# Small expert items: the evacuation of the w3 rows from PSUM moves from the scalar engine to the vector engine

A Trainium2 kernel in raw Bass, reviewed for correctness before it was run.

## The reference

~~~python
import jax, jax.numpy as jnp
from jax import lax
import numpy as np
D_MODEL = 1024
BATCH = 1
SEQ = 256
DEPTH = 2
D_A = 512
CONV_WIDTH = 3
H_B = 4
DK_B = 128
DV_B = 128
D_BK = H_B * DK_B
D_BV = H_B * DV_B
HGRN_CHUNK = 16
G_C = 4
GC_CH = 128
D_C = G_C * GC_CH
SGU_CHUNK = 128
D_FF = 2816
N_EXPERTS = 8
TOP_K = 2
D_FF_EXPERT = 2816
N_DENSE = (DEPTH + 1) // 2
N_MOE = DEPTH // 2
N_IN = 3 * D_A + 2 * D_BK + 2 * D_BV + 2 * D_C + 3 * D_MODEL
EPS = 1e-6
LB_FLOOR = 1e-30
kernel_name = "hybrid_conv_hgrn2_gmlp_moe_adaln"
def rmsnorm(x, w):
    xf = x.astype(jnp.float32)
    y = xf * lax.rsqrt(jnp.mean(xf * xf, axis=-1, keepdims=True) + EPS)
    return (y * w.astype(jnp.float32)).astype(x.dtype)
def short_conv_mixer(gate_b, gate_c, h, conv_w):
    z = gate_c * h
    seq = z.shape[1]
    zp = jnp.pad(z, ((0, 0), (CONV_WIDTH - 1, 0), (0, 0)))
    y = conv_w[0] * zp[:, CONV_WIDTH - 1:CONV_WIDTH - 1 + seq]
    for k in range(1, CONV_WIDTH):
        y = y + conv_w[k] * zp[:, CONV_WIDTH - 1 - k:CONV_WIDTH - 1 - k + seq]
    return gate_b * y
def hgrn2_mixer(q, f_raw, i, g, lb, norm_w):
    bsz, seq, _ = q.shape
    nc = seq // HGRN_CHUNK
    f32 = jnp.float32
    fr = f_raw.astype(f32)
    lb = lb.astype(f32)
    log_f = jnp.logaddexp(jnp.log(jnp.maximum(lb, LB_FLOOR)), jnp.log1p(-lb) + jax.nn.log_sigmoid(fr))
    k = (1.0 - lb) * jax.nn.sigmoid(-fr)
    qf = jax.nn.silu(q.astype(f32))
    v = i.astype(f32)
    def to_chunks(t, d):
        return t.reshape(bsz, nc, HGRN_CHUNK, H_B, d).transpose(1, 0, 3, 2, 4)
    xs = (to_chunks(qf, DK_B), to_chunks(k, DK_B), to_chunks(v, DV_B), to_chunks(log_f, DK_B))
    causal = jnp.tril(jnp.ones((HGRN_CHUNK, HGRN_CHUNK), dtype=bool))[:, :, None]
    def chunk_step(state, inp):
        qc, kc, vc, lc = inp
        b = jnp.cumsum(lc, axis=2)
        diff = b[:, :, :, None, :] - b[:, :, None, :, :]
        decay = jnp.where(causal, jnp.exp(jnp.where(causal, diff, 0.0)), 0.0)
        scores = jnp.einsum('bhtd,bhsd,bhtsd->bhts', qc, kc, decay)
        o = (jnp.einsum('bhts,bhsv->bhtv', scores, vc)
             + jnp.einsum('bhtd,bhdv->bhtv', qc * jnp.exp(b), state))
        b_last = b[:, :, -1:, :]
        new_state = (jnp.exp(b_last[:, :, 0, :])[..., None] * state
                     + jnp.einsum('bhsd,bhsv->bhdv', kc * jnp.exp(b_last - b), vc))
        return new_state, o
    state0 = jnp.zeros((bsz, H_B, DK_B, DV_B), f32)
    _, o = lax.scan(chunk_step, state0, xs)
    o = o.transpose(1, 0, 3, 2, 4).reshape(bsz, seq, H_B, DV_B)
    o = o * lax.rsqrt(jnp.mean(o * o, axis=-1, keepdims=True) + EPS) * norm_w.astype(f32).reshape(H_B, DV_B)
    o = o.reshape(bsz, seq, D_BV) * jax.nn.silu(g.astype(f32))
    return o.astype(q.dtype)
def chunked_sgu(u, v, norm_w, w_s, b_s):
    bsz, seq, _ = u.shape
    v = rmsnorm(v, norm_w)
    vg = v.reshape(bsz, seq // SGU_CHUNK, SGU_CHUNK, G_C, GC_CH)
    tril = jnp.tril(jnp.ones((SGU_CHUNK, SGU_CHUNK), dtype=w_s.dtype))
    mixed = jnp.einsum('gts,bnsgc->bntgc', w_s * tril, vg) + b_s.T[None, None, :, :, None]
    return u * mixed.reshape(bsz, seq, D_C)
def hybrid_mixer(h, lb, w_in, conv_w, hgrn_norm_w, sgu_norm_w, sgu_w, sgu_b, w_br_a, w_br_b, w_br_c, w_o):
    sizes = (D_A, D_A, D_A, D_BK, D_BK, D_BV, D_BV, D_C, D_C, D_MODEL, D_MODEL, D_MODEL)
    split_idx = np.cumsum(sizes)[:-1].tolist()
    proj = h @ w_in
    (a_b, a_c, a_h, b_q, b_f, b_i, b_g, c_u, c_v, gate_a, gate_b, gate_c) = jnp.split(proj, split_idx, axis=-1)
    y_a = short_conv_mixer(a_b, a_c, a_h, conv_w) @ w_br_a
    y_b = hgrn2_mixer(b_q, b_f, b_i, b_g, lb, hgrn_norm_w) @ w_br_b
    y_c = chunked_sgu(c_u, c_v, sgu_norm_w, sgu_w, sgu_b) @ w_br_c
    merged = jax.nn.sigmoid(gate_a) * y_a + jax.nn.sigmoid(gate_b) * y_b + jax.nn.sigmoid(gate_c) * y_c
    return merged @ w_o
def swiglu(h, w1, w3, w2):
    return (jax.nn.silu(h @ w1) * (h @ w3)) @ w2
def moe_swiglu(h, router_w, router_b, w1, w3, w2):
    logits = (h @ router_w).astype(jnp.float32) + router_b.astype(jnp.float32)
    top_v, top_i = lax.top_k(logits, TOP_K)
    top_p = jax.nn.softmax(top_v, axis=-1)
    gates = jnp.sum(jax.nn.one_hot(top_i, N_EXPERTS, dtype=jnp.float32) * top_p[..., None], axis=-2)
    gates = gates.astype(h.dtype)
    out = jnp.zeros_like(h)
    for e in range(N_EXPERTS):
        out = out + gates[..., e:e + 1] * swiglu(h, w1[e], w3[e], w2[e])
    return out
def setup_inputs(seed: int = 0) -> dict:
    key = jax.random.key(seed)
    ks = jax.random.split(key, 32)
    f32 = jnp.float32
    def nrm(k, shape, scale):
        return jax.random.normal(k, shape, f32) * scale
    return {
        "x": nrm(ks[0], (BATCH, SEQ, D_MODEL), 1.0),
        "c": nrm(ks[1], (BATCH, D_MODEL), 1.0),
        "ada_w": nrm(ks[2], (DEPTH, D_MODEL, 6 * D_MODEL), D_MODEL ** -0.5),
        "ada_b": nrm(ks[3], (DEPTH, 6 * D_MODEL), 0.02),
        "norm_mix_w": 1.0 + nrm(ks[4], (DEPTH, D_MODEL), 0.02),
        "norm_ffn_w": 1.0 + nrm(ks[5], (DEPTH, D_MODEL), 0.02),
        "w_in": nrm(ks[6], (DEPTH, D_MODEL, N_IN), D_MODEL ** -0.5),
        "conv_w": nrm(ks[7], (DEPTH, CONV_WIDTH, D_A), CONV_WIDTH ** -0.5),
        "hgrn_lb_logits": nrm(ks[8], (DEPTH, D_BK), 0.5),
        "hgrn_norm_w": 1.0 + nrm(ks[9], (DEPTH, D_BV), 0.02),
        "sgu_norm_w": 1.0 + nrm(ks[10], (DEPTH, D_C), 0.02),
        "sgu_w": nrm(ks[11], (DEPTH, G_C, SGU_CHUNK, SGU_CHUNK), SGU_CHUNK ** -0.5),
        "sgu_b": 1.0 + nrm(ks[12], (DEPTH, G_C, SGU_CHUNK), 0.1),
        "w_br_a": nrm(ks[13], (DEPTH, D_A, D_MODEL), D_A ** -0.5),
        "w_br_b": nrm(ks[14], (DEPTH, D_BV, D_MODEL), D_BV ** -0.5),
        "w_br_c": nrm(ks[15], (DEPTH, D_C, D_MODEL), D_C ** -0.5),
        "w_o": nrm(ks[16], (DEPTH, D_MODEL, D_MODEL), D_MODEL ** -0.5),
        "ffn_w1": nrm(ks[17], (N_DENSE, D_MODEL, D_FF), D_MODEL ** -0.5),
        "ffn_w3": nrm(ks[18], (N_DENSE, D_MODEL, D_FF), D_MODEL ** -0.5),
        "ffn_w2": nrm(ks[19], (N_DENSE, D_FF, D_MODEL), D_FF ** -0.5),
        "moe_router_w": nrm(ks[20], (N_MOE, D_MODEL, N_EXPERTS), D_MODEL ** -0.5),
        "moe_router_b": nrm(ks[21], (N_MOE, N_EXPERTS), 0.01),
        "moe_w1": nrm(ks[22], (N_MOE, N_EXPERTS, D_MODEL, D_FF_EXPERT), D_MODEL ** -0.5),
        "moe_w3": nrm(ks[23], (N_MOE, N_EXPERTS, D_MODEL, D_FF_EXPERT), D_MODEL ** -0.5),
        "moe_w2": nrm(ks[24], (N_MOE, N_EXPERTS, D_FF_EXPERT, D_MODEL), D_FF_EXPERT ** -0.5),
        "final_norm_w": 1.0 + nrm(ks[25], (D_MODEL,), 0.02),
    }
def reference(x, c, ada_w, ada_b, norm_mix_w, norm_ffn_w, w_in, conv_w, hgrn_lb_logits, hgrn_norm_w,
              sgu_norm_w, sgu_w, sgu_b, w_br_a, w_br_b, w_br_c, w_o, ffn_w1, ffn_w3, ffn_w2,
              moe_router_w, moe_router_b, moe_w1, moe_w3, moe_w2, final_norm_w):
    p = jax.nn.softmax(hgrn_lb_logits.astype(jnp.float32), axis=0)
    lb_all = jnp.clip(jnp.cumsum(p, axis=0) - p[0:1], 0.0, 1.0)
    c_act = jax.nn.silu(c)
    for l in range(DEPTH):
        mod = (c_act @ ada_w[l] + ada_b[l])[:, None, :]
        sh1, sc1, g1, sh2, sc2, g2 = jnp.split(mod, 6, axis=-1)
        h = rmsnorm(x, norm_mix_w[l]) * (1.0 + sc1) + sh1
        x = x + g1 * hybrid_mixer(h, lb_all[l], w_in[l], conv_w[l], hgrn_norm_w[l], sgu_norm_w[l], sgu_w[l],
                                  sgu_b[l], w_br_a[l], w_br_b[l], w_br_c[l], w_o[l])
        h = rmsnorm(x, norm_ffn_w[l]) * (1.0 + sc2) + sh2
        j = l // 2
        if l % 2 == 0:
            ffn = swiglu(h, ffn_w1[j], ffn_w3[j], ffn_w2[j])
        else:
            ffn = moe_swiglu(h, moe_router_w[j], moe_router_b[j], moe_w1[j], moe_w3[j], moe_w2[j])
        x = x + g2 * ffn
    return rmsnorm(x, final_norm_w)
_drawn_inputs = setup_inputs
def setup_inputs(seed=0):
    import zlib
    import numpy as np
    out = dict(_drawn_inputs(seed))
    spreads = {}
    factors = {'hgrn_lb_logits': 3.821,
     'hgrn_norm_w': 14.009,
     'sgu_norm_w': 17.71,
     'moe_router_b': 33.455,
     'final_norm_w': 7.944,
     'norm_ffn_w': 3.29}
    for name, (base, spread) in spreads.items():
        noise = np.random.default_rng([zlib.crc32(name.encode()), seed]).standard_normal(out[name].shape)
        drawn = base * np.exp(spread * noise) if base else spread * noise
        out[name] = __import__('jax').numpy.asarray(drawn.astype(out[name].dtype))
    for name, factor in factors.items():
        out[name] = (out[name] * factor).astype(out[name].dtype)
    return out
~~~

## The kernel before

This version passed the check below.

Parts that the change does not touch are left out, as marked.

~~~python
from contextlib import ExitStack
import concourse.bass as bass
from concourse import mybir
P = 128
F32 = mybir.dt.float32
F32R = mybir.dt.float32r
I32 = mybir.dt.int32
U32 = mybir.dt.uint32
U8 = mybir.dt.uint8
ALU = mybir.AluOpType
ACT = mybir.ActivationFunctionType
AX_X = mybir.AxisListType.X
T = 256
TT = T // P
D = 1024
KD = D // P
HB = 4
FF = 2816
NF = FF // P
NE = 8
DEPTH = 2
EPS = 1e-6
LB_FLOOR = 1e-30
NLEV = 9
CAP = 128
SMALL = CAP // 2
KINDS = "BSSBSSBB"
FIXED = NE - 1
SLOT_RANKS = [NE - 1, 0, 1, 4, 2, 3, 5, 6]
JEX = -(-T // CAP) - 1
REX = 4
assert JEX == 1 and KINDS.count("S") == 4 and [r < 4 for r in SLOT_RANKS] == [k == "S" for k in KINDS]
MAXI = NE + REX
XROWS = CAP + -(-MAXI * CAP // P) * P
YFIRST = (NE - 1) * CAP
YROWS = YFIRST + -(-((MAXI - NE + 1) * CAP + 1) // P) * P
ZERO_BLOCKS = [("y", r, P) for r in range(YFIRST, YROWS, P)] + [("x", r, P) for r in range(CAP, XROWS, P)] \
    + [("y", i * CAP + SMALL, CAP - SMALL) for i, kind in enumerate(KINDS) if kind == "S"]
COLS = {n: 512 * c for c, n in enumerate(["ab", "ac", "ah", "q", "f", "i", "g", "u", "v"])}
GATE0 = {"a": 4608, "b": 5632, "c": 6656}
NO_LEVEL = [("f", 0), ("f", 1), ("q", 0), ("q", 1), ("i", 1)]
HEAD_GROUPS = ["f", "q", "ab", "ac", "ah", "i", "v", "u", "g"]
BRANCHES = ["a", "c", "b"]
WO_ORDER = [(0, 0), (1, 0), (0, 1), (1, 1), (2, 0), (2, 1), (3, 0), (3, 1)]
ADA_B, LB_ROW, NA_ROWS = 0, 96, 104
NMIX, NFFN, CONV, HNW, SNW, NB_ROWS = 0, 16, 32, 56, 64, 72
PIECE = 1024
GROUPS = [list(range(4 * g, min(4 * g + 4, NF))) for g in range(-(-NF // 4))]
WIDE_ROWS = [0, 1]
TAIL, MIXED = 4, 5
HID = 2 * KD * len(WIDE_ROWS) + KD + KD // 2
NPC = HID + NF
MIXED0 = HID - KD // 2
RAW = 11
SPL = 6
AHEAD = SPL - 1
assert NPC % RAW == 0 and NPC % SPL == 0 and NPC % 3 == 0
NADA = 6 * DEPTH
START = [(s, h, p) for h in range(2) for s in (1, 0) for p in range(4)]
DIRECT = [(1, 0, 2), (0, 0, 2)]
PRODUCTS = [piece for piece in START if piece not in DIRECT]
START_GROUPS = HEAD_GROUPS[:2]
START_UNITS = [(0, g, j) for g in START_GROUPS for j in range(2)]
ADA_ORDER = [0, 1, 2, 3, 4, 5, 6, 7, 11, 8, 9, 10]
FFN_ADA = [5, 6, 7]
DOWN_ADA = [11]
NORM_SUMS = [7, 6, 11]
LAST_ROWS = 3
BANKWISE = NF - LAST_ROWS
DOWN_TAKE = [int(f % 2 == 0 and f < 2 * KD) for f in range(NF)]
assert sum(DOWN_TAKE) == KD * len(DOWN_ADA)
FFN_TAKE = [3, 3, 2] * 3 + [0, 0]
assert sum(FFN_TAKE) == KD * len(FFN_ADA)
FFN_SUM_AT = next(p for p in range(NF // 2) if sum(FFN_TAKE[:p + 1]) >= KD) + 1
G_W1 = [8, 8, 24, 24, 36, 44]
G_END = [16, 16, 32, 32, 40, 44]
TURN_AT = {20: (0, 1), 36: (2, 3), HID: (4,)}
TURNED = [20, 20, 36, 36, HID]
ROUTE_AT = [8, 14, 20, 26, 34]
GATHER_AT = HID + 8
SMALL_TURN = {20: 0, 23: 1, 36: 2, 39: 3, 44: 4, 47: 5}
SMALL_ROWS1 = [12, 13, 28, 29, 42, 48]
SMALL_ROWS3 = [20, 21, 36, 37, 44, 48]
SMALL_SILU = [25, 28, 41, 44, 49, 52]
SMALL_HIGH = [28, 31, 44, 47, 52, 55]
SMALL_LOW = [29, 32, 45, 48, 53, 56]
FINAL = [[slice(0, D)], [slice(0, D // 2), slice(D // 2, D)]]
LAST_TURN = 2
FILL_NORM, FILL_LOGITS = 6, 2
FILL_X, FILL_SCALE, FILL_SUM, FILL_SHIFT, FILL_CHUNK = 6, 5, 4, 3, 6
FILL_LOWER = 11
def unit_plan():
    plan = [("c", "D")] + [(("x", j), "A") for j in range(4)] + [(("vec", 0), "A")]
    for l in range(DEPTH):
        for g in HEAD_GROUPS:
            plan += [((l, g, j), "A" if g in ("f", "ab", "ac", "i", "u") else "D") for j in range(2)]
            if l == 0 and g == "q":
                plan += [(("wt", 0), "D"), (("wt", 1), "D")]
        for b in BRANCHES:
            for hh in range(2):
                plan += [((l, "gate" + b, 2 * hh + tt), "A") for tt in range(TT)]
                plan += [((l, "y" + b, 2 * hh + tt), "D") for tt in range(TT)]
        plan += [((l, "wo", j), "D") for j in range(4)]
        if l == 0:
            plan += [(("ffn", j), "D") for j in range(NF)] + [(("mod", s), "D") for s in NORM_SUMS]
    plan += [(("xtok", j), "A") for j in range(3)] + [("logits", "D")]
    plan += [(("htok", j), "A") for j in range(4)] + [(("xtok", 3), "A"), ("rank", "D")]
    plan += [(("g2", j), "A") for j in range(2)]
    return plan
def event_plan():
    plan = []
    for l in range(DEPTH):
        if l == 0:
            plan += [((0, "norm1"), "A"), (("half", 0), "D"), (("half", 1), "D")]
        else:
            plan += [((1, "norm1"), "A")]
# ... lines 117 to 125 left out
UNITS = unit_plan()
EVENTS = event_plan()
UNIT_AT = {k: n for n, (k, _) in enumerate(UNITS)}
EVENT_AT = {k: n for n, (k, _) in enumerate(EVENTS)}
# ... lines 130 to 148 left out
SIGNAL, NSPLIT = unit_signals()
# ... lines 150 to 201 left out
PIECES = dense_pieces()
RAW0 = len(PIECES)
SPLIT_POS = [pos for pos, p in enumerate(PIECES) if p[0] == "split"]
ADA_POS = [pos for pos, p in enumerate(PIECES) if p[0][0] in ("ada", "start")]
MOD_POS = [pos for pos, p in enumerate(PIECES) if p[0][0] == "mod"]
START_ADA = len(PRODUCTS)
WHOLE_AT = {len(START) // 2 - 1 + (0, 2, 4, 6)[n]: [n] for n in range(4)}
WIDE = 64
MORE_AT = len(START) + 3
ADA_DONE = {s: START_ADA + KD * n for n, s in enumerate(s for s in ADA_ORDER if s != 1)}
FFN_END = SIGNAL["ffn", NF - 1][2]
FILL_FROM = FFN_END - 10
ZERO_AT = {SPLIT_POS[FILL_FROM + 2 * n]: b for n, b in enumerate(ZERO_BLOCKS)}
# ... lines 215 to 217 left out
def program(nc, x, c, ada_w, ada_b, norm_mix_w, norm_ffn_w, w_in, conv_w, lb_logits, hgrn_norm_w,
            sgu_norm_w, sgu_w, sgu_b, w_br_a, w_br_b, w_br_c, w_o, ffn_w1, ffn_w3, ffn_w2,
            router_w, router_b, moe_w1, moe_w3, moe_w2, final_norm_w, out):
    W_BR = {"a": w_br_a, "b": w_br_b, "c": w_br_c}
    with ExitStack() as ctx:
        def sb(name, shape, dt=F32):
            return ctx.enter_context(nc.sbuf_tensor(name, shape, dt))
        def sem(name):
            return ctx.enter_context(nc.semaphore(name))
        psU = [ctx.enter_context(nc.psum_tensor(f"psU{i}", [P, 512], F32)) for i in range(4)]
        psA = [ctx.enter_context(nc.psum_tensor(f"psA{i}", [P, 512], F32)) for i in range(4)]
        T_BANKS = [psA[2 * (EVENT_AT["gather0"] % 2) + j] for j in range(2)]
        Y_BANKS = [psA[2 * ((EVENT_AT["gather0"] + 1) % 2) + j] for j in range(2)]
# ... lines 231 to 233 left out
        with ExitStack() as dense:
            hS = dense.enter_context(nc.sbuf_tensor("hS", [P, 2, KD, T], F32R))
            merged = dense.enter_context(nc.sbuf_tensor("merged", [P, KD, T], F32))
# ... lines 237 to 242 left out
        with ExitStack() as ffn:
            hid_hi = ffn.enter_context(nc.sbuf_tensor("hid_hi", [P, NF + 2, T], F32R))
            hid_16 = ffn.enter_context(nc.sbuf_tensor("hid_16", [P, 16, T], F32R))
# ... lines 246 to 285 left out
        FB, KB, QB, GB, QT, KT, ITOK, AB, AC, AH = (work[:, j, :] for j in range(10))
        VTOK, UB, GS, YB, OSQ, OSD = AB, AC, KB, FB, KT, QT
# ... lines 288 to 315 left out
        xrows = nc.dram_tensor("token_rows", (XROWS, D), F32, kind="Internal").ap()
        yrows = nc.dram_tensor("expert_rows", (YROWS, D), F32, kind="Internal").ap()
# ... lines 318 to 423 left out
        def _(sp):
# ... lines 425 to 481 left out
            def first_pieces(i, e):
                for n, (k, src) in enumerate(item_sources(e)[:RAW]):
                    lower(src)
                    sp.wait_ge(s_lo, (i - 1) * NPC + (NSPLIT + NPC - RAW + n + 1))
                    load_piece(n, k, src)
            def other_pieces(i, e):
                for n, (k, src) in list(enumerate(item_sources(e)))[RAW:]:
                    lower(src)
                    sp.wait_ge(s_lo, i * NPC + (NSPLIT + n - RAW + 1))
                    load_piece(n, k, src)
            for n, (k, src) in enumerate(item_sources(0)[:RAW]):
# ... lines 493 to 579 left out
        def _(pe):
# ... lines 581 to 604 left out
            PASSES = ((0, 0), (0, 1), (1, 0))
# ... lines 606 to 786 left out
            def mixer(l):
# ... lines 788 to 838 left out
                for j, q in WO_ORDER:
# ... lines 840 to 842 left out
                    for m in range(2):
# ... lines 844 to 846 left out
                        for kk in range(4):
                            if j == 0 and m == 0:
                                chunk_m(4 * q + kk)
                            last = tile(wo[j][:, m * T:(m + 1) * T], w, 4 * q + kk, kk * 256 + m * P,
                                        q == 0 and m == 0 and kk == 0, q == 1 and kk == 3)
                    last.then_inc(s_used, 1)
                stat_sum(stat, 2 * l)
                ada_sum(6 * l + 4, scale)
                stat_pair(stat, 2 * l + 2, 3)
                ada_sum(6 * l + 3)
            def dense_ffn():
                for pair in range(NF // 2):
                    banks = [open_unit(("ffn", 2 * pair + m)) for m in range(2)]
                    for which in range(2):
                        for q in range(2):
# ... lines 862 to 867 left out
                            for m, kk in order:
# ... lines 869 to 871 left out
                                last = tile(banks[m][:, which * T:(which + 1) * T], w, k, kk * 256 + m * P,
                                            k == 0, k == KD - 1)
                            last.then_inc(s_used, 1)
                    if pair == FFN_SUM_AT:
                        ada_sum(FFN_ADA[0])
# ... lines 877 to 889 left out
                for f in range(BANKWISE):
                    pe.wait_ge(s_flo, f + 1)
                    w = next_split()
                    down(f, w, range(KD)).then_inc(s_used, 1)
                pe.wait_ge(s_flo, NF)
                ws = [next_split() for _ in range(BANKWISE, NF)]
                for j in range(4):
                    if j == 3:
                        stat, _ = open_event((1, "norm1"))
                    for f, w in zip(range(BANKWISE, NF), ws):
                        if j == 3:
                            down(f, w, (6,))
                            last = down(f, w, (7,))
                            last.then_inc(s_used if f < NF - 1 else s_ev, 1)
                        else:
                            last = down(f, w, (2 * j, 2 * j + 1))
# ... lines 906 to 908 left out
                ada_sum(NORM_SUMS[0], scale, range(5))
                stat_sum(stat, 1).then_inc(s_used, 1)
                stat_pair(stat, 3, 3)
                ada_sum(NORM_SUMS[0], scale, range(5, KD))
# ... lines 913 to 1007 left out
            def item(i, small, next_small):
                passes = ((0, 0), (0, 1)) if small else ((0, 0), (0, 1), (1, 0))
                def piece(n, stationary, outs):
                    pe.wait_ge(s_lo, i * NPC + (NSPLIT + n + 1))
                    for xs, ws in passes:
                        for o, k, cols, first, end in outs:
                            last = mm(o, stationary(xs, k), split[:, (NSPLIT + n) % SPL, ws, cols],
                                      first and (xs, ws) == passes[0], end and (xs, ws) == passes[-1])
                    last.then_inc(s_used, 1)
                def turn(g):
                    pe.wait_ge(s_hrow, i * len(GROUPS) + (g + 1))
                    if g >= 2:
                        pe.wait_ge(s_hlo, i * len(GROUPS) + (g - 1))
                    for m in range(len(GROUPS[g])):
                        last = pe.transpose(T_BANKS[g % 2][:, m * CAP:(m + 1) * CAP],
                                            sig[0:CAP, 2 + g % 2, m * P:(m + 1) * P], ident[0:CAP, 0:CAP])
                    last.then_inc(s_turn, 1)
                def turn_halves(g):
                    pe.wait_ge(s_silu, i * len(GROUPS) + (g + 1))
                    pe.wait_ge(s_hrow, i * len(GROUPS) + (g + 1))
                    if g >= 2:
                        pe.wait_ge(s_hlo, i * len(GROUPS) + (g - 1))
                    for which in range(2):
                        for m in range(len(GROUPS[g])):
                            col = which * 4 * SMALL + m * SMALL
                            last = mm(T_BANKS[g % 2][:, col:col + SMALL], sig[:, 2 * which + g % 2, m * P:(m + 1) * P],
                                      twice, True, True)
                    last.then_inc(s_turn, 1)
                def turns(n):
                    if small and n in SMALL_TURN:
# ... lines 1038 to 1044 left out
                for r in WIDE_ROWS:
                    for which in range(2):
                        if r:
                            pe.wait_ge(s_hrow if which else s_silu, i * len(GROUPS) + 2)
                        for k in range(KD):
                            if (r, which) == (0, 0) and k % 4 == 0:
# ... lines 1051 to 1055 left out
                for which in range(2):
                    pe.wait_ge(s_hrow if which else s_silu, i * len(GROUPS) + 3)
                    for q in range(KD // 2):
                        turns(n)
                        piece(n, tokens, [(psU[2 * which][0:CAP, :], 2 * q + kk, slice(kk * 512, (kk + 1) * 512),
                                           q == 0 and kk == 0, q == KD // 2 - 1 and kk == 1) for kk in range(2)])
                        n += 1
                pe.wait_ge(s_hrow, i * len(GROUPS) + 4)
                for q in range(KD // 2):
                    piece(n, tokens, [(psU[3][0:CAP, :], 2 * q + kk, slice(kk * 512, (kk + 1) * 512),
# ... lines 1066 to 1070 left out
                for f in range(NF):
# ... lines 1072 to 1075 left out
                    if n == GATHER_AT:
                        pe.wait_ge(s_xld, (i + 1) * 16)
                        turn_tokens(psU[0:2], next_small).then_inc(s_gath, 1)
                    if f % 4 == 0:
                        pe.wait_ge(s_hlo, i * len(GROUPS) + (f // 4 + 1))
# ... lines 1081 to 1091 left out
            pe.wait_ge(s_lastg, 2)
            turn_gates(psU[0]).then_inc(s_gate, 1)
            pe.wait_ge(s_gate, 2)
            pe.wait_ge(s_yfirst, n_items)
# ... lines 1096 to 1100 left out
        def _(act):
# ... lines 1102 to 1107 left out
            def high_parts(upto):
                for n in range(split_now[0], min(upto, NSPLIT)):
                    pos = SPLIT_POS[n]
                    act.wait_ge(s_raw[pos % RAW], 16 * (pos // RAW + 1))
                    if n >= SPL:
                        act.wait_ge(s_used, n - SPL + 1)
                    copy(split[:, n % SPL, 0, :], raw[:, pos % RAW, :]).then_inc(s_hi, 1)
                split_now[0] = max(split_now[0], min(upto, NSPLIT))
            def unit(key):
# ... lines 1117 to 1122 left out
                if used:
                    high_parts(upto)
                act.wait_ge(s_used if kind == "used" else s_unit, count)
                return psU[UNIT_AT[key] % 4]
            def event(key):
                n = EVENT_AT[key]
                act.wait_ge(s_ev, n + 1)
                return psA[2 * (n % 2)], psA[2 * (n % 2) + 1]
            def copy(o, i):
                return act.activation(o, i, ACT.Copy)
            act.dma_start(stackC[0:KD, :], c.rearrange("b (r p) -> (b r) p", p=P)).then_inc(s_c, 16)
# ... lines 1134 to 1138 left out
            for j in range(4):
                copy(xT[:, 2 * j:2 * j + 2, :].rearrange("p a b -> p (a b)"), unit(("x", j))[:, :]).then_inc(s_uA, 1)
            copy(vecs[:, :], unit(("vec", 0))[:, 0:NA_ROWS + NB_ROWS]).then_inc(s_uA, 1)
            act.wait_ge(s_x, 16)
            for tt in range(TT):
# ... lines 1144 to 1148 left out
            def start_norm():
                std(vst[:, 2:4], vst[:, 0:2], D).then_inc(s_rms, 1)
                bank, _ = event((0, "norm1"))
                copy(rstd[:, :], bank[:, 0:T]).then_inc(s_eA, 1)
                for h in range(2):
                    high_parts(h)
# ... lines 1155 to 1193 left out
            def branch_high(l, n):
                act.wait_ge(s_y, 3 * l + n + 1)
                src = {"a": AH, "c": UB, "b": YB}[BRANCHES[n]]
                copy(yS[:, 0, :, :].rearrange("p a b -> p (a b)"), src).then_inc(s_yh, 1)
            def mixer(l):
                if l:
# ... lines 1200 to 1202 left out
                for g in HEAD_GROUPS:
                    for j in range(2):
# ... lines 1205 to 1210 left out
                        elif g in ("q", "g"):
                            act.activation(sig[:, j, :], bank[:, :], ACT.Sigmoid).then_inc(s_sig, 1)
                        elif g == "v":
                            link(act.activation(sig[:, 2 + j, :], bank[:, :], ACT.Square, accum_out=vst[:, j:j + 1]))
                            std(vst[:, 2 + j:3 + j], vst[:, j:j + 1], 512).then_inc(s_vst, 1)
                        else:
                            if g == "u" and j == 0:
                                act.wait_ge(s_y, 3 * l + 1)
                            copy(half({"ab": AB, "ac": AC, "i": ITOK, "u": UB}[g], j), bank[:, :]).then_inc(s_uA, 1)
                        if (g, j) == ("u", 1):
                            branch_high(l, 0)
                        if (g, j) == ("ab", 1):
                            act.wait_ge(s_h, KD * (2 * l + 1))
                            for part in range(2):
                                copy(h_back[:, part, :, :], hS[:, part, :, T - 1:P - 1:-1]).then_inc(s_back, 1)
                        if (g, j) == ("g", 0):
                            banks = event((l, "ostat"))
# ... lines 1228 to 1234 left out
                def merged_high(i):
                    act.wait_ge(s_mt, 4 * l + i + 1)
                    copy(hS[:, 0, 2 * i:2 * i + 2, :].rearrange("p a b -> p (a b)"), spares[i % 2][:, :]).then_inc(s_mh, 1)
                for n, b in enumerate(BRANCHES):
                    if n:
                        act.wait_ge(s_used, SIGNAL[l, "y" + BRANCHES[n - 1], 3][1])
                        branch_high(l, n)
                    for j in range(4):
# ... lines 1243 to 1247 left out
                        else:
                            act.wait_ge(s_mg, 8 * l + j + 1)
                        act.activation(sig[:, j, :], bank[:, :], ACT.Sigmoid).then_inc(s_uA, 1)
                    if n < 2:
                        high_parts(SIGNAL[l, "y" + b, 3][2] + 3)
# ... lines 1253 to 1259 left out
            def ffn_high(f):
                act.wait_ge(s_uD, emptied(UNITS, UNIT_AT[("ffn", f)], "D"))
                copy(hid_hi[:, f, :], sig[:, f % 4, T:2 * T]).then_inc(s_fhi, 1)
            for f in range(NF):
                bank = unit(("ffn", f))
                act.activation(sig[:, f % 4, 0:T], bank[:, 0:T], ACT.Silu).then_inc(s_sig, 1)
                if f:
                    ffn_high(f - 1)
# ... lines 1268 to 1270 left out
            def item_high(i, n):
                pos = RAW0 + n
                act.wait_ge(s_raw[pos % RAW], i * (16 * NPC // RAW) + 16 * (pos // RAW + 1))
                if MIXED0 <= n < HID:
                    act.wait_ge(s_mixed[n - MIXED0], i * 16 + 16)
                act.wait_ge(s_used, i * NPC + (USED0 + n - SPL + 1))
                copy(split[:, (NSPLIT + n) % SPL, 0, :], raw[:, pos % RAW, :]).then_inc(s_hi, 1)
            def rows_out(key, dst, j):
                copy(dst[:, j // 2, (j % 2) * 512:(j % 2 + 1) * 512], unit((key, j))[:, :]).then_inc(s_uA, 1)
            for j in range(3):
                rows_out("xtok", oacc, j)
# ... lines 1282 to 1285 left out
            for j in range(2):
                copy(g2bc[:, j * 512:(j + 1) * 512], unit(("g2", j))[:, :]).then_inc(s_uA, 1)
            item_high(0, 1)
            def tokens(bank, j):
                copy(xE[:, 0, 4 * j:4 * j + 4, :].rearrange("p a b -> p (a b)"), bank[:, 0:4 * CAP]).then_inc(s_xhi, 1)
            first_rows = psA[2 * (EVENT_AT["gather0"] % 2)], psA[2 * (EVENT_AT["gather0"] % 2) + 1]
            act.wait_ge(s_tok, 1)
# ... lines 1293 to 1296 left out
            def next_tokens(i, next_small):
                act.wait_ge(s_gath, i + 1)
                if next_small:
                    copy(xE[:, 0, :, 0:SMALL], psU[0][:, :].rearrange("p (k s) -> p k s", k=KD)).then_inc(s_xhi, 2)
                else:
                    for j in range(2):
                        tokens(psU[j], j)
            def item(i, first, next_small):
                def silu_rows(g):
                    width = len(GROUPS[g]) * P
                    act.wait_ge(s_used, i * NPC + (USED0 + G_W1[g]))
                    if g > 1:
                        act.wait_ge(s_hrow, i * len(GROUPS) + (g - 1))
                    act.activation(sig[0:CAP, g % 2, 0:width], psU[3 if g == MIXED else g % 2][0:CAP, 0:width],
                                   ACT.Silu).then_inc(s_silu, 1)
                def tiles_high(g):
                    tiles = GROUPS[g]
                    act.wait_ge(s_turn, i * len(GROUPS) + (g + 1))
                    copy(hidE[:, 0, tiles[0]:tiles[-1] + 1, :].rearrange("p a b -> p (a b)"),
                         T_BANKS[g % 2][:, 0:len(tiles) * CAP]).then_inc(s_hhi, 1)
                for n in range(NPC):
                    if n >= first:
                        item_high(i, n)
                    if first and n == AHEAD:
                        act.wait_ge(s_prob, 1)
                        act.activation(prob[:, 0:2], cur[:, 0:2], ACT.Sigmoid)
                        act.activation(prob[:, 2:4], cur[:, 0:2], ACT.Sigmoid, scale=-1.0).then_inc(s_prob, 1)
                    for g in range(len(GROUPS)):
                        if n == G_W1[g] - 1 + AHEAD:
                            silu_rows(g)
                        if n == (TURNED[g] if g < MIXED else HID + LAST_TURN) - 1 + AHEAD:
                            tiles_high(g)
                    if n == GATHER_AT - 1 + AHEAD:
                        next_tokens(i, next_small)
            def small_item(i, next_small):
                done = KINDS[:i].count("S") * len(GROUPS)
                def rows1(g):
                    width = len(GROUPS[g]) * P
                    act.wait_ge(s_used, i * NPC + (USED0 + G_W1[g]))
                    if g > 1:
                        act.wait_ge(s_turn, i * len(GROUPS) + (g - 1))
                    copy(sig[:, g % 2, 0:width], psU[3 if g == MIXED else g % 2][:, 0:width]).then_inc(s_silu, 1)
                def rows3(g):
                    width = len(GROUPS[g]) * P
                    act.wait_ge(s_used, i * NPC + (USED0 + G_END[g]))
                    three = psU[3][:, width:2 * width] if g == MIXED else psU[2 + g % 2][:, 0:width]
                    copy(sig[:, 2 + g % 2, 0:width], three).then_inc(s_hrow, 1)
                def silu_tiles(g):
                    width = len(GROUPS[g]) * SMALL
                    act.wait_ge(s_turn, i * len(GROUPS) + (g + 1))
                    if g > 1:
                        act.wait_ge(s_sprod, done + (g - 1))
                    act.activation(hidS[:, g % 2, 0, 0:width], T_BANKS[g % 2][:, 0:width], ACT.Silu).then_inc(s_ssil, 1)
                def tiles_high(g):
                    tiles = GROUPS[g]
                    act.wait_ge(s_sprod, done + (g + 1))
                    copy(hidE[:, 0, tiles[0]:tiles[-1] + 1, 0:SMALL],
                         hidS[:, g % 2, 1, 0:len(tiles) * SMALL].rearrange("p (a b) -> p a b", b=SMALL)).then_inc(s_hhi, 1)
                for n in range(NPC):
                    item_high(i, n)
                    for g in range(len(GROUPS)):
                        if n == SMALL_HIGH[g]:
                            tiles_high(g)
                        if n == SMALL_SILU[g]:
                            silu_tiles(g)
                        if n == SMALL_ROWS1[g]:
                            rows1(g)
                        if n == SMALL_ROWS3[g]:
                            rows3(g)
                    if n == GATHER_AT - 1 + AHEAD:
                        next_tokens(i, next_small)
            item(0, 3, KINDS[1] == "S")
            for i in range(1, FIXED):
                if KINDS[i] == "S":
                    small_item(i, KINDS[i + 1] == "S")
                else:
                    item(i, 0, KINDS[i + 1] == "S")
            act.wait_ge(s_items, 1)
            n_items = act.value_load(nitem[0:1, 0:1], min_val=NE, max_val=MAXI)
            with act.Fori(FIXED, n_items) as i:
                item(i, 0, False)
            std(early[:, 0:1], eps[:, :], 1)
            act.wait_ge(s_gate, 1)
            copy(gwT[0:CAP, :], psU[0][0:CAP, 0:T]).then_inc(s_gate, 1)
            for tt in range(TT):
                act.wait_ge(s_add, 2 * tt + 2)
                act.activation(work[:, 8 + tt, :], oacc[:, tt, :], ACT.Square, accum_out=vst[:, tt:tt + 1]).then_inc(s_a, 1)
                step[0] += 1
                act.wait_ge(s_a, step[0])
                std(vst[:, 2 + tt:3 + tt], vst[:, tt:tt + 1], D).then_inc(s_vst, 1)
        @block.vector
        def _(dve):
            step = [0]
            def link(ins):
                step[0] += 1
                ins.then_inc(s_v, 1)
            def settle():
                dve.wait_ge(s_v, step[0])
            split_now = [0]
            def low_parts(upto):
                for n in range(split_now[0], min(upto, NSPLIT)):
                    dve.wait_ge(s_hi, n + 1)
# ... lines 1399 to 1401 left out
            def unit(key):
# ... lines 1403 to 1406 left out
                if used:
                    low_parts(upto)
                dve.wait_ge(s_used if kind == "used" else s_unit, count)
                return psU[UNIT_AT[key] % 4]
            def lows_beside(key):
# ... lines 1412 to 1418 left out
            TTN, TS, STT = dve.tensor_tensor, dve.tensor_scalar, dve.scalar_tensor_tensor
            BV = NA_ROWS
# ... lines 1421 to 1485 left out
            def sum_squares(n):
# ... lines 1487 to 1491 left out
                settle()
                TTN(sig[:, 0, 0:T], sig[:, 0, 0:T], sig[:, 0, T:2 * T], ALU.add).then_inc(s_sqsum, 1)
            def norm(l, second):
                if second:
# ... lines 1496 to 1637 left out
            def gated(l, g, j, dst):
                bank = unit((l, g, j))
                dve.wait_ge(s_sig, SIG0[l] + {"q": 0, "g": 2}[g] + j + 1)
                TTN(half(dst, j), sig[:, j, :], bank[:, :], ALU.mult).then_inc(s_uD, 1)
            SIG0 = [0, 4 + NF]
            def turn_gating():
# ... lines 1644 to 1648 left out
            def mixer(l):
# ... lines 1650 to 1780 left out
                for n, b in enumerate(BRANCHES):
# ... lines 1782 to 1784 left out
                    for j in range(4):
# ... lines 1786 to 1796 left out
                        if n == 0:
                            TTN(m, sig[:, j, :], bank[:, :], ALU.mult).then_inc(s_uD, 1)
                        else:
                            TTN(sig[:, j, :], sig[:, j, :], bank[:, :], ALU.mult).then_inc(s_uD, 1)
                            unit_done((l, "y" + b, j))
                            if n == 2:
                                dve.wait_ge(s_mg, 8 * l + j + 1)
                            TTN(m, m, sig[:, j, :], ALU.add).then_inc(s_mg, 1)
                            if n == 2 and j == 3:
                                merged_low(2)
# ... lines 1807 to 1826 left out
            def ffn_low(f):
                dve.wait_ge(s_fhi, f + 1)
                TTN(hid_lo[f], sig[:, f % 4, T:2 * T], hid_hi[:, f, :].bitcast(F32), ALU.subtract).then_inc(s_flo, 1)
            done = 0
            for f in range(NF):
                bank = unit(("ffn", f))
                dve.wait_ge(s_sig, 4 + f + 1)
                TTN(sig[:, f % 4, T:2 * T], sig[:, f % 4, 0:T], bank[:, T:2 * T], ALU.mult).then_inc(s_uD, 1)
                if f:
                    ffn_low(f - 1)
# ... lines 1837 to 1874 left out
            def item_low(i, n):
                dve.wait_ge(s_hi, i * NPC + (NSPLIT + n + 1))
                slot = (NSPLIT + n) % SPL
                TTN(split[:, slot, 1, :], raw[:, (RAW0 + n) % RAW, :], split[:, slot, 0, :].bitcast(F32),
# ... lines 1879 to 1888 left out
            SEL, LG, ONE, TWO, GATE, POS, IDX, TMP, CNT = 0, 1, 2, 3, 4, 5, 6, 7, 11
# ... lines 1890 to 1921 left out
            NO = NE * JEX
            RANK, HOLDS, SLOT = 1, 2, 3
            OVER = {}
# ... lines 1925 to 2032 left out
            def previous_rows(i):
                dve.wait_ge(s_used, i * NPC + USED0)
                dve.wait_ge(s_yst, i * 16)
                expert_rows()
            def item(i, first, next_small):
                def hidden_rows(g):
                    width = len(GROUPS[g]) * P
                    three = psU[3][0:CAP, width:2 * width] if g == MIXED else psU[2 + g % 2][0:CAP, 0:width]
                    dve.wait_ge(s_silu, i * len(GROUPS) + (g + 1))
                    s = sig[0:CAP, g % 2, 0:width]
                    dve.wait_ge(s_used, i * NPC + (USED0 + G_END[g]))
                    TTN(sig[0:CAP, 2 + g % 2, 0:width], s, three, ALU.mult).then_inc(s_hrow, 1)
                def tiles_low(g):
                    tiles = GROUPS[g]
                    dve.wait_ge(s_hhi, i * len(GROUPS) + (g + 1))
                    h_hi, h_lo = (hidE[:, part, tiles[0]:tiles[-1] + 1, :].rearrange("p a b -> p (a b)")
                                  for part in range(2))
                    TTN(h_lo, T_BANKS[g % 2][:, 0:len(tiles) * CAP], h_hi.bitcast(F32), ALU.subtract).then_inc(s_hlo, 1)
                for n in range(NPC):
                    if n >= first:
                        item_low(i, n)
                    if first and n == ROUTE_AT[0]:
                        plan_items()
                    if first and n == ROUTE_AT[1]:
                        row_numbers()
                    if first and n == ROUTE_AT[2]:
                        early_rows()
                    if first and n in ROUTE_AT[3:]:
                        last_gates(int(n == ROUTE_AT[4]))
                    if not first and n == AHEAD - 1:
                        previous_rows(i)
                    for g in range(len(GROUPS)):
                        if n == G_END[g] + 3:
                            hidden_rows(g)
                        if n == (TURNED[g] if g < MIXED else HID + LAST_TURN) + 3:
                            tiles_low(g)
                    if n == GATHER_AT + 4:
                        next_tokens_low(i, next_small)
            def small_item(i, next_small):
                done = KINDS[:i].count("S") * len(GROUPS)
                def hidden_tiles(g):
                    width = len(GROUPS[g]) * SMALL
                    dve.wait_ge(s_ssil, done + (g + 1))
                    TTN(hidS[:, g % 2, 1, 0:width], hidS[:, g % 2, 0, 0:width],
                        T_BANKS[g % 2][:, 4 * SMALL:4 * SMALL + width], ALU.mult).then_inc(s_sprod, 1)
                def tiles_low(g):
                    tiles = GROUPS[g]
                    dve.wait_ge(s_hhi, i * len(GROUPS) + (g + 1))
                    dve.wait_ge(s_sprod, done + (g + 1))
                    TTN(hidE[:, 0, tiles[0]:tiles[-1] + 1, SMALL:CAP],
                        hidS[:, g % 2, 1, 0:len(tiles) * SMALL].rearrange("p (a b) -> p a b", b=SMALL),
                        hidE[:, 0, tiles[0]:tiles[-1] + 1, 0:SMALL].bitcast(F32), ALU.subtract).then_inc(s_hlo, 1)
                for n in range(NPC):
                    item_low(i, n)
                    if n == AHEAD - 1:
                        previous_rows(i)
                    for g in range(len(GROUPS)):
                        if n == SMALL_LOW[g]:
                            tiles_low(g)
                        if n == SMALL_SILU[g]:
                            hidden_tiles(g)
                    if n == GATHER_AT + 4:
                        next_tokens_low(i, next_small)
            item(0, 2, KINDS[1] == "S")
            for i in range(1, FIXED):
                if KINDS[i] == "S":
                    small_item(i, KINDS[i + 1] == "S")
                else:
                    item(i, 0, KINDS[i + 1] == "S")
            dve.wait_ge(s_items, 1)
            n_items = dve.value_load(nitem[0:1, 0:1], min_val=NE, max_val=MAXI)
            with dve.Fori(FIXED, n_items) as i:
                item(i, 0, False)
            dve.wait_ge(s_ygl, 64)
            for k in range(2):
                for tt in range(TT):
                    c = 2 * k + tt
                    link(STT(oacc[:, tt, :], yg[:, c, :], prob[:, c:c + 1], oacc[:, tt, :], ALU.mult, ALU.add))
                settle()
            dve.wait_ge(s_used, n_items * NPC + USED0)
            dve.wait_ge(s_yst, n_items * 16)
            expert_rows()
            for j in range(4):
                dve.wait_ge(s_sct, j + 1)
                o = oacc[:, j // 2, (j % 2) * 512:(j % 2 + 1) * 512]
                TTN(o, o, psU[j][:, :], ALU.add).then_inc(s_add, 1)
            dve.wait_ge(s_fw, 16)
            for tt in range(TT):
                dve.wait_ge(s_vst, 2 * TT + tt + 1)
                dve.reciprocal(vst[:, 4 + tt:5 + tt], vst[:, 2 + tt:3 + tt]).then_inc(s_fr, 1)
                dve.wait_ge(s_fr, 1 + tt)
                for o in FINAL[tt]:
                    STT(oacc[:, tt, o], oacc[:, tt, o], vst[:, 4 + tt:5 + tt], fwbc[:, o], ALU.mult,
                        ALU.mult).then_inc(s_fin, 1)
_INS = ["x", "c", "ada_w", "ada_b", "norm_mix_w", "norm_ffn_w", "w_in", "conv_w", "hgrn_lb_logits", "hgrn_norm_w",
        "sgu_norm_w", "sgu_w", "sgu_b", "w_br_a", "w_br_b", "w_br_c", "w_o", "ffn_w1", "ffn_w3", "ffn_w2",
        "moe_router_w", "moe_router_b", "moe_w1", "moe_w3", "moe_w2", "final_norm_w"]
def kernel(**inputs):
# ... lines 2131 to 2136 left out
    for name in _INS:
        a = _np.ascontiguousarray(inputs[name])
        arrays[f"in_{name}_dram"] = a
        args.append(nc.dram_tensor(f"in_{name}_dram", a.shape, _mybir.dt.from_np(a.dtype), kind="ExternalInput").ap())
    o = nc.dram_tensor("out_0_dram", (1, T, D), F32, kind="ExternalOutput").ap()
# ... lines 2142 to 2145 left out
~~~

## The change

In a small expert item, ScalarE copied both the w1 rows and the w3 rows out of PSUM into `sig` before TensorE turned them. The change gives the w3 copies, `rows3`, to VectorE as `tensor_copy`, so that the two evacuations run side by side and ScalarE has more time for splitting weights. The w3 copies are placed one piece earlier in VectorE's loop. An explicit wait on `s_turn` replaces the order that ScalarE's own `rows1` used to give.

~~~diff
--- before.py
+++ after.py
@@ -79,9 +79,9 @@
 ROUTE_AT = [8, 14, 20, 26, 34]
 GATHER_AT = HID + 8
 SMALL_TURN = {20: 0, 23: 1, 36: 2, 39: 3, 44: 4, 47: 5}
 SMALL_ROWS1 = [12, 13, 28, 29, 42, 48]
-SMALL_ROWS3 = [20, 21, 36, 37, 44, 48]
+SMALL_ROWS3 = [19, 20, 35, 36, 43, 47]
 SMALL_SILU = [25, 28, 41, 44, 49, 52]
 SMALL_HIGH = [28, 31, 44, 47, 52, 55]
 SMALL_LOW = [29, 32, 45, 48, 53, 56]
 FINAL = [[slice(0, D)], [slice(0, D // 2), slice(D // 2, D)]]
@@ -1335,13 +1335,8 @@
                     act.wait_ge(s_used, i * NPC + (USED0 + G_W1[g]))
                     if g > 1:
                         act.wait_ge(s_turn, i * len(GROUPS) + (g - 1))
                     copy(sig[:, g % 2, 0:width], psU[3 if g == MIXED else g % 2][:, 0:width]).then_inc(s_silu, 1)
-                def rows3(g):
-                    width = len(GROUPS[g]) * P
-                    act.wait_ge(s_used, i * NPC + (USED0 + G_END[g]))
-                    three = psU[3][:, width:2 * width] if g == MIXED else psU[2 + g % 2][:, 0:width]
-                    copy(sig[:, 2 + g % 2, 0:width], three).then_inc(s_hrow, 1)
                 def silu_tiles(g):
                     width = len(GROUPS[g]) * SMALL
                     act.wait_ge(s_turn, i * len(GROUPS) + (g + 1))
                     if g > 1:
@@ -1360,10 +1355,8 @@
                         if n == SMALL_SILU[g]:
                             silu_tiles(g)
                         if n == SMALL_ROWS1[g]:
                             rows1(g)
-                        if n == SMALL_ROWS3[g]:
-                            rows3(g)
                     if n == GATHER_AT - 1 + AHEAD:
                         next_tokens(i, next_small)
             item(0, 3, KINDS[1] == "S")
             for i in range(1, FIXED):
@@ -2069,8 +2062,15 @@
                     if n == GATHER_AT + 4:
                         next_tokens_low(i, next_small)
             def small_item(i, next_small):
                 done = KINDS[:i].count("S") * len(GROUPS)
+                def rows3(g):
+                    width = len(GROUPS[g]) * P
+                    dve.wait_ge(s_used, i * NPC + (USED0 + G_END[g]))
+                    if g > 1:
+                        dve.wait_ge(s_turn, i * len(GROUPS) + (g - 1))
+                    three = psU[3][:, width:2 * width] if g == MIXED else psU[2 + g % 2][:, 0:width]
+                    dve.tensor_copy(sig[:, 2 + g % 2, 0:width], three).then_inc(s_hrow, 1)
                 def hidden_tiles(g):
                     width = len(GROUPS[g]) * SMALL
                     dve.wait_ge(s_ssil, done + (g + 1))
                     TTN(hidS[:, g % 2, 1, 0:width], hidS[:, g % 2, 0, 0:width],
@@ -2090,8 +2090,10 @@
                         if n == SMALL_LOW[g]:
                             tiles_low(g)
                         if n == SMALL_SILU[g]:
                             hidden_tiles(g)
+                        if n == SMALL_ROWS3[g]:
+                            rows3(g)
                     if n == GATHER_AT + 4:
                         next_tokens_low(i, next_small)
             item(0, 2, KINDS[1] == "S")
             for i in range(1, FIXED):
~~~

## The check

The check is the build for the chip, then a run in the instruction-level simulator with its race detector on. The run must end, and the outputs must be finite and agree with the reference within bounds. The ways it can end:

A. it passes
B. a data race: two accesses to the same memory (SBUF, PSUM or DRAM) that nothing orders, a PSUM bank conflict among them
C. a semaphore race: a wait that different increments can meet, or an increment or clear that is not ordered with a wait and can change what the wait sees
D. deadlock or hang: instructions wait on each other for ever, whether the build finds the cycle, the simulator stops, or the run times out
E. NaN or inf turns up in an output or on the way
F. wrong values: finite, but they differ from the reference by more than the check allows
G. a read of memory that was never written or still holds another tile's data, or an access out of bounds
H. the build refuses the kernel: no space, an operand or instruction that the hardware rules do not allow, or a check of the builder such as low-precision accumulation
I. the chip stops the program with an error

## The review, before the run

**Counts.** NPC is 66 and there are six groups. Each small item still adds six to `s_hrow`, one per `rows3(g)`, so the bases `i * len(GROUPS)` hold. VectorE is now the only producer in both item kinds, since `hidden_rows` also runs there. This makes the semaphore simpler than before.

**`sig[:, 2 + g % 2]`.** VectorE writes it and PE reads it in `turn_halves`, after `pe.wait_ge(s_hrow, i * len(GROUPS) + (g + 1))`. Reuse within an item is covered by the new `dve.wait_ge(s_turn, i * len(GROUPS) + (g - 1))`. For g of 0 and 1, the wait on `s_used` at `USED0 + 16` of this item follows the previous item's turns 4 and 5 in PE order. Safe.

**psU[2] and psU[3] against PE writes.**
- Pieces 24 to 31 wait for `s_hrow` at +2.
- The tail's w3 pieces wait for +3.
- The mixed pieces wait for +4.
- The next item's w3 pieces come after turn 5, which waited for +6.

All are safe.

**Deadlock.** VectorE reaches `rows3` after its low parts 19, 20, 35, 36, 43 and 47. It then needs 16, 16, 32, 32, 40 and 44 pieces used, and the lows for those pieces are already done.
- The `s_turn` waits for g = 2 to 5 need turns 0 to 3, which PE issues before pieces 20, 23, 36 and 39.
- Turn 4, before piece 44, needs `tiles_low(2)` at n = 45. `item_high(45)` needs only 40 pieces used.
- Turn 5, before piece 47, needs `rows1(5)` at ScalarE's n = 48, `rows3(5)` at n = 47 and `tiles_low(3)` at n = 48. `item_high(48)` needs 43 used, and PE has used 47.

No cycle is found.

**T_BANKS.** `hidden_tiles` still waits on `s_ssil`, and turn g still waits on `s_hlo`. Untouched.

**Shapes and numerics.** Both sides are `[128, width]`, with a width of 512, or 256 for the mixed group. It is a plain copy on another engine into a tile that VectorE already writes in large items. One PSUM input is legal. Values should not change.

**ScalarE and VectorE on one PSUM bank.** For groups 0 to 4 the w1 rows are in psU[0] or psU[1] and the w3 rows are in psU[2] or psU[3], so the engines are on different banks. The mixed group differs: both halves are in psU[3].
- ScalarE's `rows1(5)` reads `psU[3 if g == MIXED else g % 2][:, 0:width]`, columns 0 to 255.
- VectorE's `rows3(5)` reads `psU[3][:, width:2 * width]`, columns 256 to 511.
- Both cover all 128 partitions, so they share every quadrant.

Each waits for `s_used` at `USED0 + 44` and `s_turn` at 4, and neither waits for the other. `rows1(5)` signals `s_silu`, which `rows3` never reads. `rows3(5)` signals `s_hrow`, which only PE reads in a small item.

The piece pipeline does not order them either. `item_low(47)` orders VectorE only after ScalarE's `item_high(47)`, which comes before `rows1(5)` at n = 48. `item_high(48)` needs 43 used pieces and nothing from `rows3(5)`. The two reads are concurrent in all four small items.

The Trainium skill's page "PSUM — Partial Sum Buffer" says that different engines on the same bank and quadrant collide even when both read, and on disjoint columns too. Before the change both copies ran on ScalarE, in order. The large item is also ordered, because `hidden_rows` waits for `s_silu` before it reads psU[3].

This pair deserves the least trust. The remaining doubt is whether the detector counts two reads of disjoint columns. No bytes conflict, and in a DMA-paced run VectorE's copy may finish before ScalarE's starts. A detector that needs a write or a real overlap in time would then stay silent. A wait for `s_silu` at `i * len(GROUPS) + 6` in the mixed case would close it.

Chances: A 0.36, B 0.56, C 0.01, D 0.03, E 0.005, F 0.015, G 0.005, H 0.01, I 0.005.

Forecast: B

## The result

The version failed with a data race.

~~~text
PsumBankConflict: PSUM bank conflict (core 0): Activation READ(psU3) and the earlier DVE READ(psU3) both use PSUM bank 3, partitions 0-31, and nothing orders them: the earlier instruction is DVE instruction #1013 and engine Activation is only synchronized with DVE instructions through #1008. Two engines may not access one 2048-byte PSUM bank within the same 32-partition quadrant at the same time, reads included and whether or not their bytes overlap (here partitions 0-127 on DVE and 0-127 on Activation): the bank is one single-ported RAM per partition and the hardware does not arbitrate. On trn2 the NEFF runs to completion and NRT reports TRAINIUM_NC_ERROR_TYPE_PSUM_COLLISION (NRT_EXEC_COMPLETED_WITH_ERR, code 1004), a colliding read can return corrupted data and a colliding Activation or DVE write is mostly dropped; measured for every pairing of a PE write, an Activation read or write and a DVE read or write in one block, clean across quadrants and across banks. Order the two with a semaphore wait, or put them on different banks. (neuron-cc's scheduler fences such pairs, in a pass concourse does not run; Tile serializes the accesses to each PSUM bank.)
Prior Instruction I-16003 : DVE TensorCopy wait:S[hidden_rows_turned]>=10 out=[dt.float32@sig_set+1536:[[2048, 128], [1, 256]]] in=[dt.float32@psU3_set+256:[[512, 128], [1, 256]]]  update:S[hidden_rows_ready]++1
Current Instruction I-12201 : ACT Activation wait:S[hidden_rows_turned]>=10 out=[dt.float32@sig_set+512:[[2048, 128], [1, 256]]] in=[dt.float32@psU3_set:[[512, 128], [1, 256]], 0, 1, 0] func=ActivationFunctionType.Copy  update:S[hidden_silu_rows]++1
~~~

## The repair

A later version passed the same check. Against the failing version:

~~~diff
--- before.py
+++ after.py
@@ -74,19 +74,19 @@
 FFN_SUM_AT = next(p for p in range(NF // 2) if sum(FFN_TAKE[:p + 1]) >= KD) + 1
 G_W1 = [8, 8, 24, 24, 36, 44]
 G_END = [16, 16, 32, 32, 40, 44]
 TURN_AT = {20: (0, 1), 36: (2, 3), HID: (4,)}
 TURNED = [20, 20, 36, 36, HID]
 ROUTE_AT = [8, 14, 20, 26, 34]
 GATHER_AT = HID + 8
 SMALL_TURN = {20: 0, 23: 1, 36: 2, 39: 3, 44: 4, 47: 5}
 SMALL_ROWS1 = [12, 13, 28, 29, 42, 48]
-SMALL_ROWS3 = [19, 20, 35, 36, 43, 47]
+SMALL_ROWS3 = [19, 20, 35, 36, 43, 48]
 SMALL_SILU = [25, 28, 41, 44, 49, 52]
 SMALL_HIGH = [28, 31, 44, 47, 52, 55]
 SMALL_LOW = [29, 32, 45, 48, 53, 56]
 FINAL = [[slice(0, D)], [slice(0, D // 2), slice(D // 2, D)]]
 LAST_TURN = 2
 FILL_NORM, FILL_LOGITS = 6, 2
 FILL_X, FILL_SCALE, FILL_SUM, FILL_SHIFT, FILL_CHUNK = 6, 5, 4, 3, 6
 FILL_LOWER = 11
 def unit_plan():
@@ -2062,18 +2062,20 @@
                     if n == GATHER_AT + 4:
                         next_tokens_low(i, next_small)
             def small_item(i, next_small):
                 done = KINDS[:i].count("S") * len(GROUPS)
                 def rows3(g):
                     width = len(GROUPS[g]) * P
                     dve.wait_ge(s_used, i * NPC + (USED0 + G_END[g]))
                     if g > 1:
                         dve.wait_ge(s_turn, i * len(GROUPS) + (g - 1))
+                    if g == MIXED:
+                        dve.wait_ge(s_silu, i * len(GROUPS) + (g + 1))
                     three = psU[3][:, width:2 * width] if g == MIXED else psU[2 + g % 2][:, 0:width]
                     dve.tensor_copy(sig[:, 2 + g % 2, 0:width], three).then_inc(s_hrow, 1)
                 def hidden_tiles(g):
                     width = len(GROUPS[g]) * SMALL
                     dve.wait_ge(s_ssil, done + (g + 1))
                     TTN(hidS[:, g % 2, 1, 0:width], hidS[:, g % 2, 0, 0:width],
                         T_BANKS[g % 2][:, 4 * SMALL:4 * SMALL + width], ALU.mult).then_inc(s_sprod, 1)
                 def tiles_low(g):
                     tiles = GROUPS[g]
~~~

## Which parts matter

Each of these was run through the same check:

- only the part of the repair at lines 83 to 83 (from `SMALL_ROWS3 = [19, 20, 35, 36, 43, 47]`) of the failing version: failed with a data race ("PsumBankConflict: PSUM bank conflict (core 0): DVE READ(psU3) and the earlier Activation READ(psU3) both use PSUM bank 3, partitions 0-31, and nothing orders them: the earlier instruction is Activation instruction #584 and engine DVE is only synchronized with Activation instructions through #583. Two engines may not access one 2048-byte PSUM bank within the same 32-partition quadrant at the same time, reads included and whether or not their bytes overlap (here partitions 0-127 on Activation and 0-127 on DVE): the bank is one single-ported RAM per partiti")
- only the part of the repair at lines 2071 to 2071 (from `three = psU[3][:, width:2 * width] if g == MIXED else psU[2 + g % 2][:`) of the failing version: passed the check

## Why

The fault is the mixed group, g = MIXED = 5, of a small item. Its w1 and w3 rows lie in one PSUM bank. ScalarE's `rows1` reads columns 0 to 255 through `psU[3 if g == MIXED else g % 2][:, 0:width]`. The moved `rows3` reads columns 256 to 511 on VectorE through `psU[3][:, width:2 * width] if g == MIXED`. Both cover all 128 partitions, so they share every quadrant of the bank.

Before the change both copies ran on ScalarE, at n = 48, and one engine's order kept them apart. After it, `rows3(5)` sits on VectorE with a wait on `s_used` at `USED0 + G_END[5]`, that is 44, and a wait on `s_turn`. `rows1(5)` has the same two conditions, since `G_W1[5]` is also 44. Both are released by TensorE's work, and neither waits for the other.

The tool's instructions fit this. Both wait for `S[hidden_rows_turned]>=10`. With `i * len(GROUPS) + (g - 1)` that is 6·1 + 4, so i = 1, the first small item. VectorE writes `sig_set+1536`, which is `sig[:, 3, ...]`, from `psU3_set+256`. ScalarE writes `sig_set+512` from the start of `psU3_set`.

The weight-splitting pipeline does not help. With `rows3(5)` at n = 47, VectorE has only followed ScalarE through `item_high(47)`, and `rows1(5)` comes after `item_high(48)`. In the other direction, the tool knows ScalarE to be synchronized with VectorE only through #1008, while the copy is #1013.

The added wait removes the fault: `dve.wait_ge(s_silu, i * len(GROUPS) + (g + 1))` under `if g == MIXED`. `s_silu` rises six times per item, so in item i the value 6i + 6 is reached only by `rows1(5)`, when its copy completes. VectorE then reads psU[3] after ScalarE has finished. Run alone, with the copy still at n = 47, this wait passed the check. It makes a real order between the two reads, so it is a cure and not a way round the detector.

The wait closes no cycle at n = 47. `rows1(5)` comes after ScalarE's `item_high(48)`, which needs 43 pieces used, and itself needs 44 pieces and turns 0 to 3. VectorE's low parts through 47 are done by then.

Moving `SMALL_ROWS3[5]` from 47 to 48 is neither needed nor enough. Run alone it failed with the two engines in the other order: VectorE was synchronized with ScalarE through #583, and the earlier read was #584. That fits the code, where `item_low(48)` waits for `item_high(48)` and `rows1(5)` comes directly after that on ScalarE. The move lets VectorE reach the new wait later, which may shorten a stall; no timing is shown.

Groups 0 to 4 need no such wait between their own two copies, because their w1 rows are in psU[0] or psU[1] and their w3 rows in psU[2] or psU[3]. `rows3(1)` and `rows3(3)` also read psU[3], but TensorE's mixed pieces wait for `s_hrow` at +4, and `rows1(5)` waits for those pieces through `s_used`.

The evidence does not settle whether, or for how long, the two reads would overlap in time. It also does not name VectorE's instruction #1008.

## On a chip

Yes, if the two reads overlap in time. The Trainium skill's page "PSUM — Partial Sum Buffer" reports that reads by ScalarE and VectorE of one bank and quadrant raise a collision even at disjoint columns: the run ends with status 1004 and colliding reads mostly return wrong data. The code allows that overlap, but no chip run of this kernel is shown.

## The review in hindsight

The review forecast B and named the pair that the tool reported. The deciding step was treating the mixed group apart from groups 0 to 4: it put `rows1(5)` on columns 0 to 255 and `rows3(5)` on columns 256 to 511 of the same psU[3], over all partitions. It then asked whether any wait joins the two engines. It ruled out `s_silu`, `s_hrow` and the piece pipeline, with `item_low(47)` against `rows1(5)` at n = 48.

Its comparison with the large item, where `hidden_rows` waits for `s_silu` before it reads psU[3], showed what was missing. The wait it proposed is the part of the repair that passed alone.

Its remaining doubt, whether the detector would count two reads of disjoint columns, is answered by the message: "reads included and whether or not their bytes overlap". No real flaw is found.

## What to carry to other kernels

When a PSUM read moves from one engine to another, list every other access to that bank and quadrant that the old engine's program order had kept apart, reads and disjoint columns included. Check special cases of the bank choice one by one, since a group that packs two operands into one bank breaks a rule that holds for all the others. Placing the copy at another loop step did not order it; a semaphore wait on the other engine's read did.
